# A change to a kernel

A Trainium2 kernel in Tile. Each change is traced through the code before it is run; then its result is given, and at the end why.

## The inputs

From the reference program:

~~~python
D_MODEL = 1024
BATCH = 1
SEQ = 256
DEPTH = 2
CHUNK = 64
Q_BLOCK = 128
D_MIX = D_MODEL
LRU_WIDTH = D_MIX // 2
LRU_BLOCKS = 8
LRU_BLOCK_W = LRU_WIDTH // LRU_BLOCKS
CONV_W = 4
RG_C = 8.0
ATTN_WIDTH = D_MIX - LRU_WIDTH
DIFF_HEADS = 4
DIFF_VDIM = ATTN_WIDTH // DIFF_HEADS
DIFF_DH = DIFF_VDIM // 2
ROPE_THETA = 10000.0
D_IN = 2 * LRU_WIDTH + 3 * ATTN_WIDTH
D_FF = 3 * D_MODEL
N_EXPERTS = 8
TOP_K = 2
N_DENSE = (DEPTH + 1) // 2
N_MOE = DEPTH // 2
EPS = 1e-6
MAX_OFFSET_CHUNKS = 64
kernel_name = 'hybrid_rglru_diffattn_moe_adaln'
~~~

The reference program's inputs, by name, type and shape:

~~~text
x: float32 [1, 256, 1024]
c: float32 [1, 1024]
positions: int32 [1, 256]
ada_w: float32 [2, 1024, 6144]
ada_b: float32 [2, 6144]
ln1_g: float32 [2, 1024]
ln2_g: float32 [2, 1024]
w_in: float32 [2, 1024, 2560]
conv_w: float32 [2, 4, 512]
conv_b: float32 [2, 512]
gate_a_w: float32 [2, 8, 64, 64]
gate_a_b: float32 [2, 512]
gate_x_w: float32 [2, 8, 64, 64]
gate_x_b: float32 [2, 512]
lru_lambda: float32 [2, 512]
lam_q1: float32 [2, 64]
lam_k1: float32 [2, 64]
lam_q2: float32 [2, 64]
lam_k2: float32 [2, 64]
subln_g: float32 [2, 128]
w_out: float32 [2, 1024, 1024]
ffn_w_gate: float32 [1, 1024, 3072]
ffn_w_up: float32 [1, 1024, 3072]
ffn_w_down: float32 [1, 3072, 1024]
moe_router: float32 [1, 1024, 8]
moe_w_gate: float32 [1, 8, 1024, 3072]
moe_w_up: float32 [1, 8, 1024, 3072]
moe_w_down: float32 [1, 8, 3072, 1024]
final_g: float32 [1024]
~~~

## The kernel

This version passes the check below. Parts that the changes do not touch are left out, as marked.

~~~python
import math
from contextlib import ExitStack
import numpy as np
import concourse.bass as bass
import concourse.tile as tile
from concourse import mybir
F32 = mybir.dt.float32
F32R = mybir.dt.float32r
I32 = mybir.dt.int32
U32 = mybir.dt.uint32
AF = mybir.ActivationFunctionType
ALU = mybir.AluOpType
AX = mybir.AxisListType
PSUM = bass.MemoryType.PSUM
P = 128
D = 1024
S = 256
NT = S // P
NK = D // P
L = 2
H = 4
NE = 8
DFF = 3072
NU = DFF // 512
EPS = 1e-6
SCALE = 64 ** -0.5
LINIT = [0.8 - 0.6 * math.exp(-0.3 * l) for l in range(L)]
RAW_BUFS = 10
RAW = 2048
PIECE = 1024
# ... lines 31 to 38 stand in the diff
LONG, MIDDLE = 3, 5
BIG = [p < LONG for p in PLACES]
MID = [LONG <= p < MIDDLE for p in PLACES]
HALF = P // 2
QUAD = P // 4
SLOTS = [P if b else HALF + QUAD * m for b, m in zip(BIG, MID)]
BASE = [sum(SLOTS[:j]) for j in range(NE)]
HI = 4
# ... lines 47 to 53 stand in the diff
START0 = [0, 2, 0, 2, 0, 2, 0, 0, 0]
ADA1 = [5, 1, 2]
FLIP, FLIP0, SILU, MUL, MUL0 = 3, 5, 3, 1, 2
BOTH = 0
# ... lines 58 to 62 left out
class Kernel:
    def __init__(self, ctx, tc, a):
        self.ctx, self.tc, self.nc, self.a = ctx, tc, tc.nc, a
        ctx.enter_context(tc.manual_schedule())
        self.const = ctx.enter_context(tc.tile_pool(name="const", bufs=1))
        self.core = ctx.enter_context(tc.tile_pool(name="core", bufs=1))
        self.rawp = ctx.enter_context(tc.tile_pool(name="rawp", bufs=RAW_BUFS))
        self.whp = ctx.enter_context(tc.tile_pool(name="whp", bufs=SPLIT_BUFS))
        self.wlp = ctx.enter_context(tc.tile_pool(name="wlp", bufs=SPLIT_BUFS))
        self.small = ctx.enter_context(tc.tile_pool(name="small", bufs=2))
        self.stream = []
# ... lines 74 to 81 left out
    def want(self, ap):
        self.stream += [[(lambda h=h: ap[h]), None] for h in range(2)]
    def split_at(self, i):
        return i < len(self.stream) and i not in self.whole
    def load(self, ap, pool=None, tag="raw", bufs=RAW_BUFS):
        t = (pool or self.rawp).tile([P, RAW], F32, tag=tag, name="raw", bufs=bufs)
        self.nc.sync.dma_start(t, ap)
# ... lines 89 to 108 stand in the diff
        for _ in range(n):
            c = self.spos * PIECE // RAW
            assert c in self.whole
            self.spos += RAW // PIECE
            if self.stream[c][1] is None:
                self.fetch()
            out.append([w.rearrange("p (a b) -> p a b", a=2) for w in self.stream[c][1]])
        return out
    def split_next(self, whole=True):
# ... lines 118 to 122 left out
        raw = self.stream[c][1][h // PIECE]
        wh = self.whp.tile([P, PIECE], F32R, tag="wh", name="wh")
        wl = self.wlp.tile([P, PIECE], F32R, tag="wl", name="wl")
# ... lines 126 to 133 left out
    def quarter(self, n):
        self.tick()
        self.refill()
        return self.piece(n)
# ... lines 138 to 145 left out
        for _ in range(n):
            self.nc.tensor.matmul(ps, lhsT=self.ones, rhs=self.ones, start=True, stop=True)
    def after(self, n, fn):
        self.later.append([n, fn])
# ... lines 150 to 159 left out
    def mm3(self, out, xh, xl, wh, wl, start, stop, w_stationary=False):
        mm = self.nc.tensor.matmul
        if w_stationary:
            mm(out, lhsT=wh, rhs=xh, start=start, stop=False)
            mm(out, lhsT=wh, rhs=xl, start=False, stop=False)
            mm(out, lhsT=wl, rhs=xh, start=False, stop=stop)
        else:
            mm(out, lhsT=xh, rhs=wh, start=start, stop=False)
            mm(out, lhsT=xh, rhs=wl, start=False, stop=False)
            mm(out, lhsT=xl, rhs=wh, start=False, stop=stop)
    def setup(self):
        nc, a, const = self.nc, self.a, self.const
# ... lines 172 to 176 left out
        work = self.work
# ... lines 178 to 195 left out
        first = [a["ada"][0, 0, q, h] for q in range(4) for h in range(2)]
# ... lines 197 to 204 left out
        self.rows = [self.mod_row(0, 0), None, None]
        self.ident = cst[:, C_ID:C_ID + P]
        self.tri = cst[:, C_TRI:C_TRI + P]
        self.iota = cst[:, C_IOTA:C_IOTA + P]
# ... lines 209 to 211 left out
        self.slots = cst[:, C_SLOTS:C_SLOTS + NE]
        self.base = cst[:, C_BASE:C_BASE + NE]
        self.tok = cst[:, C_TOK:C_TOK + NT]
# ... lines 215 to 280 left out
        row = pool.tile([P, 512], F32, tag=f"row{g}", name=f"row{g}")
# ... lines 282 to 286 left out
        ps = self.psum.tile([P, 512], F32, tag="ada", name="adaps")
# ... lines 288 to 293 left out
        nc.vector.tensor_tensor(row, ps, row, op=ALU.add)
# ... lines 295 to 297 left out
        ps = self.psum.tile([P, 256], F32, tag=bank, name="adaps")
# ... lines 299 to 308 left out
    def ada_sums(self, l, g, half, acc):
        nc = self.nc
        for i in range(NK if half is None else 4):
            raw = self.load(self.a["ada"][l, g, i // 2 + (0 if half is None else 2 * half), i % 2])
            for j in range(2):
                src = raw[:, j * 1024:(j + 1) * 1024]
# ... lines 315 to 322 left out
        ps = self.psum.tile([P, n], F32, tag=bank, name="adaps")
# ... lines 324 to 326 left out
        nc.vector.tensor_tensor(row, ps, row, op=ALU.add)
    def ada_quarters(self, row):
        nc = self.nc
        for q in range(4):
            ps = self.psum.tile([P, P], F32, tag="ada", name="adaps")
            for h in range(2):
                raw = self.ahead.pop(0)
# ... lines 334 to 345 left out
        cp = self.psum.tile([P, 4], F32, tag="tr", name="colps")
# ... lines 347 to 352 left out
    def first_cols(self, l, half):
        nc = self.nc
        row = self.rows[0]
        cp = self.psum.tile([P, 2, 4], F32, tag="tr", name="colps")
# ... lines 357 to 366 left out
    def mod_cols(self, row, w, name):
        nc = self.nc
        cp = self.psum.tile([P, 4, 4], F32, tag="tr", name="colps")
        for q in range(4):
            nc.tensor.matmul(cp[:, q, :], lhsT=row[:, q * P:(q + 1) * P], rhs=self.sel, start=True, stop=True)
        cols = self.small.tile([P, 2, 4], F32, tag=name, name=name, bufs=1)
        nc.vector.tensor_copy(cols, cp[:, :, 2 * w:2 * w + 2].rearrange("p q j -> p j q"))
        return cols.rearrange("p j q -> p (j q)")
    def scale_cols(self, l):
        nc = self.nc
        cp = self.psum.tile([P, 2, 4], F32, tag="tr", name="colps")
        for q in range(2):
            nc.tensor.matmul(cp[:, q, :], lhsT=self.rows[2][:, q * P:(q + 1) * P], rhs=self.sel, start=True, stop=True)
        g = self.small.tile([P, 4, 2], F32, tag="gain2", name="gain2", bufs=1)
# ... lines 381 to 388 stand in the diff
            for i in range(2):
                j = 2 * jj + i
# ... lines 391 to 396 stand in the diff
            gp = self.psum.tile([P, 512], F32, tag=banks, name="rowps")
            nc.tensor.matmul(gp, lhsT=self.sel[:, 2 * w + jj:2 * w + jj + 1].to_broadcast([P, P]), rhs=row, start=True, stop=True)
            nc.scalar.activation(out[:, jj * 512:(jj + 1) * 512], gp, AF.Copy, scale=scale)
    def rsqrt(self, ss, n, cnt, name):
        nc = self.nc
        v, y, u = [self.small.tile([P, cnt], F32, tag=name + w, name=name + w) for w in "vyu"]
# ... lines 403 to 435 left out
    def normed(self, t, y=None):
        if y is None:
            y, = self.inv_rms(t)
        xn = self.wide("xn")
        self.nc.vector.tensor_scalar(xn, self.x[:, t, :], y, self.RMS_FACTOR, op0=ALU.mult, op1=ALU.mult)
        return xn
    def wide(self, name):
        self.wides += 1
        return self.core.tile([P, D], F32, tag=f"xn{self.wides % 2}", name=name)
    def flip(self, banks, xn, t, b0):
        for n, ps in enumerate(banks):
# ... lines 447 to 451 left out
    def halves(self, name):
        return Halves([self.core.tile([P, 4, S], F32R, tag=f"{name}{i}", name=name) for i in range(2)])
    def modulate(self, hh, hl, b, ps, gain, shift, one=False):
# ... lines 455 to 462 left out
    def cut(self, hi, lo, src, act=False):
# ... lines 464 to 468 left out
        nc.vector.tensor_tensor(lo, src, hi.bitcast(F32), op=ALU.subtract)
    def proj_T(self, ps, hh, hl, ks):
        n = PIECE // 128 // len(ks)
        for m in range(0, 2, n):
            wh, wl = self.quarter(PIECE // 128)
# ... lines 474 to 483 left out
    def queries_keys(self, z, hh, hl, k):
        wh, wl = self.quarter(2)
        mm = self.nc.tensor.matmul
        tiles = [slice(t * P, (t + 1) * P) for t in range(NT)]
        for t, ts in enumerate(tiles):
            for x in (hh, hl):
                for i in range(2):
                    mm(z[i][t], lhsT=x[:, k, ts], rhs=wh[:, i, :], start=(k == 0 and x is hh), stop=False)
        for t, ts in enumerate(tiles):
            for i in range(2):
                mm(z[i][t], lhsT=hh[:, k, ts], rhs=wl[:, i, :], start=False, stop=(k == NK - 1))
    def columns(self, ps, xh, xl):
        for g in range(4):
            wh, wl = self.quarter(2)
            for t in range(len(ps)):
                ts = slice(t * P, (t + 1) * P)
# ... lines 500 to 505 stand in the diff
            n = i // 2
            for t in range(len(ps)):
                ts = slice(t * P, (t + 1) * P)
                for j in range(2):
                    b = i % 2 * 2 + j
                    self.mm3(ps[t][n], xh[:, b, ts], xl[:, b, ts], wh[:, j, :], wl[:, j, :],
                             first and b == 0, last and b == 3)
    def rows_by_token(self, ps, xh, xl, first, done, ahead=2):
# ... lines 514 to 516 left out
        for t in range(len(ps)):
            ts = slice(t * P, (t + 1) * P)
            for n in range(2):
                for b in range(4):
                    wh, wl = ws[2 * n + b // 2]
# ... lines 522 to 535 left out
    def by_head(self, w, t, out):
        tp = self.psum.tile([P, H, P], F32, tag="tr", name="qkT")
# ... lines 538 to 597 left out
        for ps in yps:
# ... lines 599 to 609 left out
        ps = [self.psum.tile([P, 2, S], F32, tag="s", name="sps") for _ in range(2)]
# ... lines 611 to 637 left out
        tp = self.psum.tile([P, 2, NT, P], F32, tag="tr", name="pT")
# ... lines 639 to 665 left out
        tp = self.psum.tile([P, H, P], F32, tag=("tr", "o0")[t], name="oT")
# ... lines 667 to 673 left out
        ns = slice(n * 512, (n + 1) * 512)
# ... lines 675 to 678 left out
    def glu_T(self, xh, xl):
        nc = self.nc
        hh = self.work.tile([P, 4, S], F32R, tag="fh", name="fh", bufs=2)
        hl = self.work.tile([P, 4, S], F32R, tag="fl", name="fl", bufs=2)
        sg = [self.work.tile([P, 2, S], F32, tag="sg", name="sg", bufs=2) for _ in range(2)]
        banks = []
# ... lines 685 to 699 left out
    def glu_unit(self, u, nt, xh, xl):
        nc = self.nc
        hh = self.work.tile([P, 4, nt * P], F32R, tag="fh", name="fh", bufs=2)
        hl = self.work.tile([P, 4, nt * P], F32R, tag="fl", name="fl", bufs=2)
# ... lines 704 to 715 left out
        def flip(t):
            tp = self.psum.tile([P, 4, P], F32, tag="tr", name="hT")
# ... lines 718 to 724 left out
    def down_unit(self, u, ps, hT):
        self.rows_of(ps, hT[0], hT[1], u == 0, u == NU - 1)
    def glu_half(self, eh):
        nc = self.nc
        hT = self.work.tile([P, 4, P], F32, tag="fh", name="hTs", bufs=2)
        sg = self.work.tile([P, 512], F32, tag="sg", name="sgs", bufs=2)
        pss = []
        for name in ("gps", "ups"):
# ... lines 733 to 742 left out
            if name == "gps":
                self.after(1, lambda: nc.scalar.activation(sg, pss[0], AF.Silu))
        def flip():
            tp = self.psum.tile([P, 4, P], F32, tag="tr", name="hTp")
            for b in range(4):
                nc.tensor.transpose(tp[:, b, :], sg[:, b * P:(b + 1) * P], self.ident)
            self.after(1, lambda: nc.scalar.activation(hT, tp, AF.Copy))
        self.after(1, lambda: nc.vector.tensor_tensor(sg, sg, pss[1], op=ALU.mult))
        self.after(3, flip)
# ... lines 752 to 763 stand in the diff
        hA = self.work.tile([P, 4, P], F32, tag="fh", name="hTm", bufs=2)
        hB = self.work.tile([P, 4, HALF], F32, tag="ef", name="hTm2", bufs=2)
        sA = self.work.tile([P, 512], F32, tag="sg", name="sgm", bufs=2)
        sB = self.work.tile([P, 512], F32, tag="fl", name="sgm2", bufs=2)
        gp, up, bp = [self.psum.tile([P, 512], F32, tag="gu", name=name) for name in ("gps", "ups", "bps")]
        q = lambda i: slice(i * QUAD, (i + 1) * QUAD)
        top = slice(HALF, P)
        def flip(out, src, rows, ident, w):
            tp = self.psum.tile([P, 4, w], F32, tag="tr", name="hTp")
# ... lines 773 to 775 left out
        for h in range(2):
# ... lines 777 to 790 left out
            for i in range(4):
# ... lines 792 to 794 left out
                for w in range(2):
                    for c in range(2):
                        nc.tensor.matmul(bp[q(2 * w + c), :], lhsT=eh[:, k, q(2)], rhs=ws[w][c][i // 2][:, i % 2, :],
                                         start=k == 0, stop=k == NK - 1)
        self.after(1, lambda: nc.scalar.activation(sB[top], bp[0:HALF], AF.Silu))
        self.after(1, lambda: flip(hA, sA, slice(0, P), self.ident, P))
        self.after(2, lambda: nc.vector.tensor_tensor(sB[top], sB[top], bp[top], op=ALU.mult))
        self.after(4, lambda: flip(hB, sB, top, self.ident[top, HALF:], HALF))
        return hA, hB
    def down_mid(self, i, y, hT):
# ... lines 805 to 824 stand in the diff
        first = len(self.stream)
        entry = lambda ap, i, h: [lambda: ap(i)[h], None]
        for i in range(4):
            if i < 3:
                for h in range(2):
                    for ap in (g, u):
                        self.stream += [entry(ap, 2 * i + c, h) for c in range(2)]
            if i > 0:
                self.stream += [entry(d, 2 * i - 2 + c, n) for c in range(2) for n in range(2)]
        self.whole |= set(range(first, len(self.stream)))
    def want_half(self, g, u, d):
        first = len(self.stream)
# ... lines 837 to 868 left out
    def mix_start(self, l, xn, setup=None):
# ... lines 870 to 877 left out
        hh, hl = self.halves("hh"), self.halves("hl")
# ... lines 879 to 882 left out
        banks = {}
# ... lines 884 to 942 left out
    def layer_mix(self, l, xn, setup=None):
        nc, after, T = self.nc, self.after, TICKS[l]
# ... lines 945 to 993 left out
            mh[i], ml[i] = [self.core.tile([P, 4, S], F32R, tag=f"{n}{i}", name=n) for n in ("hh", "hl")]
# ... lines 995 to 1004 left out
        hh, hl = self.mix_start(l, xn)
# ... lines 1006 to 1012 left out
        ps = [[self.psum.tile([P, 512], F32, tag="wo", name="wops") for _ in range(2)] for _ in range(NT)]
# ... lines 1014 to 1046 left out
        banks = self.flip_banks(4, "h")
# ... lines 1048 to 1051 left out
        banks, y, gate = self.mix_end(l, out)
        for _ in range(2):
# ... lines 1054 to 1059 left out
        hh, hl = self.halves("hh"), self.halves("hl")
# ... lines 1061 to 1069 left out
        ps = [[self.psum.tile([P, 512], F32, tag="acc", name="dps") for _ in range(2)] for _ in range(NT)]
        hT = None
# ... lines 1072 to 1078 left out
        rows = []
# ... lines 1080 to 1086 left out
        self.rows = rows + [self.mod_row(l + 1, 2)]
# ... lines 1088 to 1096 left out
    def route(self, out):
        nc, small = self.nc, self.small
        banks, y, gate2 = self.mix_end(L - 1, out)
# ... lines 1100 to 1130 left out
        for _ in range(HI):
# ... lines 1132 to 1143 left out
        def gates():
# ... lines 1145 to 1148 left out
            nc.vector.tensor_tensor(e, e, sm.to_broadcast([P, NT, 2]), op=ALU.mult)
            nc.vector.tensor_tensor(m, m, e[:, :, :, None].to_broadcast([P, NT, 2, NE]), op=ALU.mult)
            nc.vector.tensor_tensor(gate, m[:, :, 0, :], m[:, :, 1, :], op=ALU.add)
        self.after(4, gates)
        e = small.tile([P, NT, 2], F32, tag="tope", name="tope")
        nc.vector.tensor_tensor(e, top[:, :, 0:2], top[:, :, 0:1].to_broadcast([P, NT, 2]), op=ALU.subtract)
        rk = self.psum.tile([P, NT, NE], F32, tag="rk", name="rk")
        nc.tensor.matmul(rk[:, 0, :], lhsT=self.tri, rhs=mem[:, 0, :], start=True, stop=True)
        nc.tensor.matmul(rk[:, 1, :], lhsT=self.ones, rhs=mem[:, 0, :], start=True, stop=False)
# ... lines 1158 to 1164 stand in the diff
        self.spread(LISTS, self.sort(mem))
        return rank
    def keep(self, t, xn):
        self.nc.gpsimd.dma_start(self.rows_in[t * P:(t + 1) * P], xn)
    def sort(self, mem):
        nc, const = self.nc, self.const
        f = [self.small.tile([P, NE], F32, tag=f"sort{i}", name=f"sort{i}", bufs=1) for i in range(5)]
        cnt, key, place, cap, ef = f
        q = const.tile([P, NE, NE], F32, tag="order", name="order")
        self.eid = const.tile([P, NE], I32, tag="eid", name="eid")
        self.most = const.tile([P, 1], I32, tag="most", name="most")
        self.rankp, self.gatep, self.over = [const.tile([P, NT, NE], F32, tag=n, name=n)
# ... lines 1177 to 1179 left out
        js = lambda w: w[:, :, None].to_broadcast([P, NE, NE])
        all_ = self.psum.tile([P, NE], F32, tag="tr", name="all")
# ... lines 1182 to 1184 left out
        nc.vector.scalar_tensor_tensor(key, cnt, float(NE), self.tie, op0=ALU.mult, op1=ALU.add)
        nc.vector.tensor_tensor(tmp, ks(key), js(key), op=ALU.is_gt)
        nc.vector.tensor_reduce(place, tmp, axis=AX.X, op=ALU.add)
        nc.vector.tensor_tensor(q, js(self.places), ks(place), op=ALU.is_equal)
        nc.vector.tensor_tensor(tmp, q, ks(self.iota[:, 0:NE]), op=ALU.mult)
        nc.vector.tensor_reduce(ef, tmp, axis=AX.X, op=ALU.add)
        nc.vector.tensor_copy(self.eid, ef)
        yield
        for src, out in ((self.rank, self.rankp), (self.gate, self.gatep)):
            for t in range(NT):
# ... lines 1195 to 1200 stand in the diff
        nc.vector.tensor_scalar(cap, cap, float(QUAD), float(HALF), op0=ALU.mult, op1=ALU.add)
        nc.vector.tensor_tensor(self.over, self.rank, cap[:, None, :].to_broadcast([P, NT, NE]), op=ALU.subtract)
        nc.vector.tensor_tensor(cnt, cnt, cap, op=ALU.subtract)
# ... lines 1204 to 1223 stand in the diff
        nc.vector.scalar_tensor_tensor(ok, self.rankp, 0.5, ok, op0=ALU.is_gt, op1=ALU.mult)
        nc.vector.tensor_tensor(key, self.rankp, ts(self.base), op=ALU.add)
        nc.vector.tensor_tensor(key, key, ok, op=ALU.mult)
        top = self.small.tile([P, NT, 8], F32, tag="keys", name="keys", bufs=1)
# ... lines 1228 to 1230 left out
        self.mine = const.tile([P, 2, NT], F32, tag="mine", name="mine")
        self.where = const.tile([P, 2, NT], U32, tag="where", name="where")
# ... lines 1233 to 1248 left out
    def gather_first(self, xn):
        nc, work = self.nc, self.work
# ... lines 1251 to 1254 left out
        for b in range(0, NK, 2):
            ps = self.psum.tile([P, 2, P], F32, tag="h", name="gaps")
            for i in range(2):
                bs = slice((b + i) * P, (b + i + 1) * P)
                for t in range(NT):
                    nc.tensor.matmul(ps[:, i, :], lhsT=xn[t][:, bs], rhs=pl[:, t, :], start=t == 0, stop=t == 1)
            self.bring(0, outs, b, ps)
            self.split_rest()
        self.taken[0] = outs, None
# ... lines 1264 to 1271 stand in the diff
        for i in range(2):
            nc.scalar.activation(ef[:, i, :], ps[:, i, :], AF.Identity, scale=self.gain2[:, b + i:b + i + 1],
                                 bias=self.shift2[:, b + i:b + i + 1])
        if BIG[j]:
# ... lines 1276 to 1281 stand in the diff
            gx = self.core.tile([P, D], F32, tag=f"hh{n}", name="gx")
            nc.gpsimd.indirect_dma_start(gx[0:w], None, self.rows_in,
                                         bass.IndirectOffsetOnAxis(ap=self.tokens[0:w, j:j + 1], axis=0))
            got.append((gx, self.slot_tiles(j)))
        yield
        for (gx, outs), j in zip(got, js):
            w = SLOTS[j]
            pt = None
# ... lines 1290 to 1296 stand in the diff
                nc.scalar.activation(pt, tp, AF.Copy)
            for h in range(0, NK, 4):
                ps = self.psum.tile([P, 4, w], F32, tag="sc", name="gaps")
                for i in range(4):
                    nc.tensor.transpose(ps[:, i, :], gx[0:w, (h + i) * P:(h + i + 1) * P], self.ident[0:w, 0:w])
                yield
# ... lines 1303 to 1306 left out
    def store_big(self, j, y):
        nc = self.nc
        o = self.core.tile([P, D], F32, tag="xn0", name="yo")
        for n in range(2):
            ns = slice(n * 512, (n + 1) * 512)
            nc.vector.tensor_tensor(o[:, ns], y[n], self.g2[:, ns], op=ALU.mult)
            if n == 0:
                yield
        nc.gpsimd.dma_start(self.rows_out[BASE[j]:BASE[j] + P], o)
        yield
    def store_half(self, j, y):
        nc = self.nc
        o = self.core.tile([P, D], F32, tag="xn0", name="yo")
        self.store_part(j, y, o, 0)
# ... lines 1321 to 1330 stand in the diff
        o = self.core.tile([P, D], F32, tag="xn0", name="yo")
        odd = self.core.tile([P, 512], F32, tag="row2", name="yodd")
        q = lambda i: slice(i * QUAD, (i + 1) * QUAD)
        for n in range(2):
            nc.scalar.activation(odd[q(2 * n)], y[1][q(2 * n + 1)], AF.Copy)
        self.store_part(j, y[0], o, 0)
        yield
        for n in range(2):
# ... lines 1339 to 1345 stand in the diff
        nc = self.nc
# ... lines 1347 to 1354 stand in the diff
        yield
        for t in range(NT):
            for i in range(2):
                nc.vector.scalar_tensor_tensor(self.x[:, t, :], got[2 * t + i], self.mine[:, i, t:t + 1], self.x[:, t, :],
                                               op0=ALU.mult, op1=ALU.add)
                yield
# ... lines 1361 to 1369 stand in the diff
            for n in range(2):
                rows = slice(n * HALF, (n + 1) * HALF)
                ps = self.psum.tile([P, 512], F32, tag="sc4", name="scps")
                nc.tensor.matmul(ps, lhsT=pt[rows, t, :], rhs=yf[rows], start=True, stop=True)
                pss[n] = ps
            yield
            for n in range(2):
                ns = slice(n * 512, (n + 1) * 512)
# ... lines 1378 to 1381 left out
    def scatter(self, e, y, pt, gate):
        nc = self.nc
        for n in range(2):
            ns = slice(n * 512, (n + 1) * 512)
            yf = self.core.tile([P, 512], F32, tag="row2", name="yf")
            nc.vector.tensor_tensor(yf, y[n], self.g2[:, ns], op=ALU.mult)
            yield
            yy = self.core.tile([P, 2, 512], F32R, tag="xn0", name="yy")
# ... lines 1390 to 1395 left out
                ps = self.psum.tile([P, 512], F32, tag="sc", name="scps")
# ... lines 1397 to 1413 left out
    def experts(self, out):
        nc, a = self.nc, self.a
        self.work = self.moe
        self.junk = "sg"
        self.taken = {}
        rank = self.route(out)
        steps = self.gather_first(out)
        next(steps)
# ... lines 1422 to 1427 stand in the diff
            if j % 2 == 0 and not last:
                self.spread(GATHER, self.gather([i for i in (j + 1, j + 2) if i < NE]))
            if last:
                self.after(30, self.final_gain)
                self.after(40, self.sums_of_all)
                self.spread(COMBINE, self.combine())
            hT = None
            if BIG[j]:
                y = [self.psum.tile([P, 512], F32, tag="ye", name="yps") for _ in range(2)]
# ... lines 1437 to 1445 stand in the diff
                for i in range(3):
                    new = self.glu_mid(outs[0])
                    if hT is not None:
                        self.down_mid(i - 1, y, hT)
                    hT = new
                self.down_mid(2, y, hT)
                steps = self.store_mid(j, y)
            else:
                y = self.psum.tile([P, 512], F32, tag="ye", name="yps")
                for i in range(3):
# ... lines 1456 to 1458 left out
                    hT = new
# ... lines 1460 to 1462 left out
                steps = self.scatter_last(j, y, pt) if last else self.store_half(j, y)
            if not last:
                self.spread(STORE, steps)
        for _ in steps:
            pass
        self.final()
        self.overflow(self.gate)
    def overflow(self, gate):
# ... lines 1471 to 1477 stand in the diff
                self.stream_plain(e, 0, gate, xn)
            with tc.If(n > P):
                for e in range(NE):
                    self.stream_plain(e, P, gate, xn)
# ... lines 1482 to 1486 left out
    def stream_plain(self, e, base, gate, xn):
        nc, work, a = self.nc, self.work, self.a
        pl = work.tile([P, NT, P], F32, tag="pl", name="pl2", bufs=1)
        self.place(self.over, e, base, pl, slice(0, P))
        tp = self.psum.tile([P, NT, P], F32, tag="tr", name="plT2")
        for t in range(NT):
# ... lines 1493 to 1499 stand in the diff
                bs = slice((b + i) * P, (b + i + 1) * P)
                for t in range(NT):
                    nc.tensor.matmul(ps[:, i, :], lhsT=xn[t][:, bs], rhs=pl[:, t, :], start=t == 0, stop=t == 1)
            for i in range(4):
                nc.scalar.activation(ef[:, b + i, :], ps[:, i, :], AF.Identity,
                                     scale=self.gain2[:, b + i:b + i + 1], bias=self.shift2[:, b + i:b + i + 1])
        y = [self.psum.tile([P, 512], F32, tag="ye", name="yps2") for _ in range(2)]
        for u in range(NU):
            pss = []
            for w in ("mg", "mu"):
                raw = [self.load(a[w][e, u, h]).rearrange("p (k c) -> p k c", k=4) for h in range(2)]
                ps = self.psum.tile([P, 512], F32, tag="gu", name="gups2")
                for k in range(NK):
                    nc.tensor.matmul(ps, lhsT=ef[:, k, :], rhs=raw[k // 4][:, k % 4, :], start=(k == 0), stop=(k == NK - 1))
# ... lines 1514 to 1516 left out
            nc.vector.tensor_tensor(s, s, pss[1], op=ALU.mult)
            tp = self.psum.tile([P, 4, P], F32, tag="tr", name="hT2")
            for b in range(4):
# ... lines 1520 to 1535 stand in the diff
        self.after(25, lambda: self.mod_rows(self.fg, row, 0, "sc", self.RMS_FACTOR))
    def inv_rms_all(self):
        nc = self.nc
        v, y, u = [self.small.tile([P, NT], F32, tag=f"a{n}", name=n, bufs=1) for n in "vyu"]
        ss = self.all_ss
        nc.vector.scalar_tensor_tensor(v, ss[:, :, 0], D * EPS, ss[:, :, 1], op0=ALU.add, op1=ALU.add)
# ... lines 1542 to 1546 left out
    def final(self):
        nc = self.nc
        o = [[self.work.tile([P, 512], F32, tag=("fh", "fl")[n], name="o", bufs=2) for n in range(2)] for _ in range(NT)]
        for n in range(2):
            ns = slice(n * 512, (n + 1) * 512)
            nc.gpsimd.tensor_tensor(o[0][n], self.x[:, 0, ns], self.fg[:, ns], op=ALU.mult)
        y = self.inv_rms_all()
        for n in range(2):
            ns = slice(n * 512, (n + 1) * 512)
            for t in range(NT):
                if t == 0:
                    nc.scalar.activation(o[t][n], o[t][n], AF.Copy, scale=y[:, t:t + 1])
# ... lines 1559 to 1565 stand in the diff
            for c in range(5):
                self.want(a["win"][l, c])
            for c in (0, 1):
                self.want(a["wout"][l, c])
            if l == 0:
                self.want_glu(a["fg"], a["fu"], a["fd"])
            else:
                self.first = len(self.stream)
# ... lines 1574 to 1578 left out
        ps = self.ctx.enter_context(pool(name="psum", bufs=1, space=PSUM))
        self.psum = Banks(ps, dict(ada=[0], warm=[7], tr=[7], hm=[3, 4], z=[1, 2, 5, 6], x=[3, 4], y=[1, 2], s=[5, 6], lg=[3, 4],
                                   v=[3, 4], o0=[1], o1=[2], wo=[5, 3, 6, 4], row=[1, 2], row1=[2, 1], h=[3, 1, 5, 2],
                                   lps=[6, 4], rk=[6], gT=[6, 7, 5, 0], acc=[3, 4, 1, 2], sums=[5], gu=[0, 5, 6], ye=[1, 2],
                                   sc=[3, 4], sc4=[3, 4, 0, 5]))
        self.ss, self.all_ss = {}, None
        with pool(name="pre", bufs=1) as self.pre:
            for l in range(L):
                with pool(name="mix", bufs=1) as self.work:
                    setup = None
                    if l == 0:
                        xn = []
# ... lines 1591 to 1594 left out
                    xn = self.layer_mix(l, xn, setup)
                if l == 0:
                    with pool(name="dense", bufs=1) as self.work:
                        xn = self.dense(l, xn)
# ... lines 1599 to 1604 left out
        self.tiles = tiles
# ... lines 1606 to 1610 left out
class Banks:
    def __init__(self, pool, uses):
        self.pool, self.uses, self.at = pool, uses, {u: 0 for u in uses}
# ... lines 1614 to 1616 left out
    def tile(self, shape, dtype, tag, name):
        banks = self.uses[tag]
        b = banks[self.at[tag] % len(banks)]
        self.at[tag] += 1
        n = int(np.prod(shape[1:]))
        t = self.pool.tile([P, 512], dtype, tag=f"bank{b}", name=name, bufs=1)[:, :n]
        if len(shape) == 3:
            t = t.rearrange("p (a b) -> p a b", a=shape[1])
        if len(shape) == 4:
            t = t.rearrange("p (a b c) -> p a b c", a=shape[1], b=shape[2])
        return t
def layout(i):
# ... lines 1629 to 1645 left out
    cols = [1024 + np.arange(1024), np.arange(512), 512 + np.arange(512), 2048 + np.arange(512)]
    out = []
    for n, c in enumerate(cols):
# ... lines 1649 to 1651 left out
        else:
            w = W[:, :, c].reshape(L, NK, P, 4, P)
            out.append(f(w.transpose(0, 2, 1, 3, 4) if n == 3 else w.transpose(0, 2, 3, 1, 4)).reshape(L, P, 4096))
    r["win"] = f(np.stack(out, 1))
    rows = lambda w: f(np.moveaxis(w.reshape(w.shape[:-2] + (w.shape[-2] // 512, 4, P, 2, 512)), (-3, -2), (-4, -3))).reshape(
        w.shape[:-2] + (w.shape[-2] // 512, P, 4096))
    colsof = lambda w: f(np.moveaxis(w.reshape(w.shape[:-2] + (NK, P, NU, 512)), (-2, -3, -4), (-4, -3, -2))).reshape(
        w.shape[:-2] + (NU, P, 4096))
# ... lines 1660 to 1666 stand in the diff
    r["x"] = f(f(i["x"])[0].reshape(NT, P, D).transpose(1, 0, 2))
    r["ccol"] = f(f(i["c"])[0].reshape(NK, P).T)
    pos = f(i["positions"])[0]
    r["inv"] = f(np.broadcast_to((10000.0 ** (-np.arange(0, 64, 2) / 64)).astype(np.float32), (P, 32)))
    r["posc"] = f(pos.reshape(NT, P).T)
    r["pos"] = f(np.concatenate([np.broadcast_to(pos, (P, S)), pos.reshape(NT, P).T], 1))
# ... lines 1673 to 1721 left out
~~~

## The check

Each version is built for the chip and then run in the instruction-level simulator with its race detector on. The run must end, and the outputs must be finite and agree with the reference within bounds. A version can fail by a data race, a semaphore race, a deadlock, NaN or inf, wrong values, a read of memory that it has not written, or a refusal by the build. The simulator fills memory that was never written with NaN and refuses most reads of bytes that still belong to an earlier tile. Tile gives a tile its slot at its first write; tiles of one tag take their slots in the order in which the code first writes them, while other ready work may be reordered; a deadlock over slots is found when the kernel is built.

## Change 1, to the kernel above

~~~diff
--- before.py
+++ after.py
@@ -31,8 +31,8 @@
 SPLIT_BUFS = 4
 AHEAD = 3
 FIRST = [1, 9, 8]
-LISTS = [9, 3, 3, 2, 3]
-GATHER = [22, 12, 2, 3, 2, 3, 2]
+LISTS = [9, 3, 3]
+GATHER = [16, 4, 10, 12, 2, 3, 2, 3, 2]
 STORE = [1, 1, 2, 2]
 COMBINE = [6, 28, 1]
 PLACES = [0, 5, 1, 2, 6, 3, 4, 7]
@@ -47,7 +47,8 @@
 MORE = [0, 0, 0]
 START1 = [1, 0, 1]
 WARM = {"start": [0, 1, 3], "ffn": [1, 4, 7], "mix": [3, 3, 1], "logits": [0, 0], "rank": [3, 2]}
-GATE2 = 11
+GATE2 = 40
+ONCE = 3
 ORDER = 'cst x a posc a inv par w a a w a a pos w a lam a w'
 QPOS = 0
 ONE = 4
@@ -89,20 +90,22 @@
         return t
     def fetch(self):
         i, e = next((i, e) for i, e in enumerate(self.stream) if e[1] is None)
-        i -= self.first
-        more = i % (RAW_BUFS + 3) - RAW_BUFS if i >= 0 else -1
-        if more < 1:
-            t = self.load(e[0](), *((self.moe, "raw2", 1) if more == 0 else ()))
-            e[1] = [t[:, h:h + PIECE] for h in range(0, RAW, PIECE)]
+        k, n = i - self.first, RAW_BUFS + 3
+        if n <= k < n + ONCE:
+            tiles = [((self.moe, "eh1", 1), (self.moe, "eh2", 1)), ((self.moe, "el1", 1), (self.core, "hh1", 1)),
+                     ((self.core, "xn0", 1), (self.const, "g2", 1))][k - n]
         else:
-            if more == 1:
-                e[1] = [self.core.tile([P, PIECE], F32, tag=f"hl{h}", name="raw") for h in range(2)]
-            else:
-                e[1] = [self.moe.tile([P, PIECE], F32, tag="raw3", name="raw", bufs=1),
-                        self.core.tile([P, PIECE], F32, tag="xn1", name="raw")]
-            ap = e[0]()
-            for h, t in enumerate(e[1]):
-                self.nc.sync.dma_start(t, ap[:, h * PIECE:(h + 1) * PIECE])
+            k -= ONCE if k >= n else 0
+            slot = k % n - RAW_BUFS if k >= 0 else -1
+            if slot < 1:
+                t = self.load(e[0](), *((self.moe, "raw2", 1) if slot == 0 else ()))
+                e[1] = [t[:, h:h + PIECE] for h in range(0, RAW, PIECE)]
+                return
+            tiles = [((self.core, "hl0", 1), (self.core, "hl1", 1)), ((self.moe, "raw3", 1), (self.core, "xn1", 1))][slot - 1]
+        e[1] = [pool.tile([P, PIECE], F32, tag=tag, name="raw", bufs=bufs) for pool, tag, bufs in tiles]
+        ap = e[0]()
+        for h, t in enumerate(e[1]):
+            self.nc.sync.dma_start(t, ap[:, h * PIECE:(h + 1) * PIECE])
     def raws(self, n):
         assert not self.ready and self.spos * PIECE % RAW == 0
         out = []
@@ -381,8 +384,10 @@
         lng = self.par[:, l, Q_LN2:Q_LN2 + NK].rearrange("p (j q) -> p j q", j=4)
         nc.vector.scalar_tensor_tensor(g, cp.rearrange("p q j -> p j q"), 1.0, lng, op0=ALU.add, op1=ALU.mult)
         self.gain2 = g.rearrange("p j q -> p (j q)")
-    def second_gate(self, banks="row"):
-        nc = self.nc
+    def second_gate(self, banks="row", halves=False):
+        nc = self.nc
+        if halves:
+            self.g2h = self.moe.tile([P, 512], F32, tag="g2h", name="g2h")
         self.g2 = self.const.tile([P, D], F32, tag="g2", name="g2")
         for jj in range(2):
             gp = self.psum.tile([P, 2, 256], F32, tag=banks, name="rowps")
@@ -391,6 +396,9 @@
                 nc.tensor.matmul(gp[:, i, :], lhsT=self.sel[:, j:j + 1].to_broadcast([P, P]),
                                  rhs=self.rows[2][:, 256:], start=True, stop=True)
             nc.scalar.activation(self.g2[:, jj * 512:(jj + 1) * 512], gp, AF.Copy)
+            if halves:
+                rows = slice(jj * HALF, (jj + 1) * HALF)
+                nc.scalar.activation(self.g2h[rows], gp[rows].rearrange("p a b -> p (a b)"), AF.Copy)
     def mod_rows(self, out, row, w, banks="row", scale=1.0):
         nc = self.nc
         for jj in range(2):
@@ -500,6 +508,11 @@
                 for kk in range(2):
                     k = 2 * g + kk
                     self.mm3(ps[t], xh[:, k, ts], xl[:, k, ts], wh[:, kk, :], wl[:, kk, :], k == 0, k == NK - 1)
+    def rows_of_expert(self, ps, xh, xl, first, last):
+        for b in range(4):
+            wh, wl = self.quarter(2)
+            for n in range(2):
+                self.mm3(ps[n], xh[:, b, :], xl[:, b, :], wh[:, n, :], wl[:, n, :], first and b == 0, last and b == 3)
     def rows_of(self, ps, xh, xl, first, last):
         for i in range(4):
             wh, wl = self.quarter(2)
@@ -752,12 +765,13 @@
         return hT
     def down_half(self, i, y, hT):
         for c in range(2):
-            w = self.raws(2)
             for b in range(4):
+                if b % 2 == 0:
+                    w, = self.raws(1)
                 self.tick()
                 for n in range(2):
                     self.nc.tensor.matmul(y[n * HALF:(n + 1) * HALF, :], lhsT=hT[:, b, c * HALF:(c + 1) * HALF],
-                                          rhs=w[n][b // 2][:, b % 2, :], start=i == 0 and c == 0 and b == 0,
+                                          rhs=w[b % 2][:, n, :], start=i == 0 and c == 0 and b == 0,
                                           stop=i == 2 and c == 1 and b == 3)
     def glu_mid(self, eh):
         nc = self.nc
@@ -805,20 +819,21 @@
         hA, hB = hT
         q = lambda i: slice(i * QUAD, (i + 1) * QUAD)
         for c in range(2):
-            w = self.raws(2)
             first = i == 0 and c == 0
             last = i == 2 and c == 1
             def rest(bs):
                 for b in bs:
                     for n in range(2):
-                        self.nc.tensor.matmul(y[1][q(2 * n + b % 2), :], lhsT=hB[:, b, q(c)], rhs=w[n][b // 2][:, b % 2, :],
+                        self.nc.tensor.matmul(y[1][q(2 * n + b % 2), :], lhsT=hB[:, b, q(c)], rhs=w[b % 2][:, n, :],
                                               start=first and b < 2, stop=last and b > 1)
             for b in range(4):
+                if b % 2 == 0:
+                    w, = self.raws(1)
                 self.tick()
                 for n in range(2):
                     for s in range(2):
                         self.nc.tensor.matmul(y[0][q(2 * n + s), :], lhsT=hA[:, b, q(2 * c + s)],
-                                              rhs=w[n][b // 2][:, b % 2, :], start=first and b == 0, stop=last and b == 3)
+                                              rhs=w[b % 2][:, n, :], start=first and b == 0, stop=last and b == 3)
                 if b % 2 == 0:
                     rest((b, b + 1))
     def want_mid(self, g, u, d):
@@ -1158,7 +1173,7 @@
         nc.tensor.matmul(rk[:, 1, :], lhsT=self.tri, rhs=mem[:, 1, :], start=False, stop=True)
         self.warm(WARM["rank"][1])
         self.after(1, lambda: gate2(1))
-        self.after(GATE2, lambda: self.second_gate("sc"))
+        self.after(GATE2, lambda: self.second_gate("sc", True))
         rank = self.const.tile([P, NT, NE], F32, tag="rank", name="rank")
         nc.vector.scalar_tensor_tensor(rank, rk, 1.0, mem, op0=ALU.add, op1=ALU.mult)
         self.rank, self.gate = rank, gate
@@ -1195,6 +1210,10 @@
                 tmp = self.small.tile([P, NE, NE], F32, tag="sortq", name="sortq", bufs=1)
                 nc.vector.tensor_tensor(tmp, q, ks(src[:, t, :]), op=ALU.mult)
                 nc.vector.tensor_reduce(out[:, t, :], tmp, axis=AX.X, op=ALU.add)
+            if src is self.rank:
+                self.tokens = const.tile([P, NE], U32, tag="tokens", name="tokens")
+                self.rankm = const.tile([P, NT, NE], F32, tag="rankm", name="rankm")
+                nc.vector.tensor_scalar(self.rankm, out, -1.0, None, op0=ALU.add)
             yield
         nc.vector.tensor_scalar(cap, place, LONG - 0.5, None, op0=ALU.is_lt)
         nc.vector.scalar_tensor_tensor(cap, place, MIDDLE - 0.5, cap, op0=ALU.is_lt, op1=ALU.add)
@@ -1204,20 +1223,6 @@
         nc.vector.tensor_reduce(key[:, 0:1], cnt, axis=AX.X, op=ALU.max)
         nc.vector.tensor_scalar(key[:, 0:1], key[:, 0:1], 0.0, None, op0=ALU.max)
         nc.vector.tensor_copy(self.most, key[:, 0:1])
-        one = [self.core.tile([P, NE, P], F32, tag=f"hh{t}", name="one") for t in range(NT)]
-        rankm = self.small.tile([P, NT, NE], F32, tag="rankm", name="rankm", bufs=1)
-        nc.vector.tensor_scalar(rankm, self.rankp, -1.0, None, op0=ALU.add)
-        for t in range(NT):
-            nc.vector.tensor_tensor(one[t], self.iota[:, None, :].to_broadcast([P, NE, P]),
-                                    rankm[:, t, :, None].to_broadcast([P, NE, P]), op=ALU.is_equal)
-        yield
-        ps = self.psum.tile([P, NE], F32, tag="tr", name="tokps")
-        for j in range(1, NE):
-            for t in range(NT):
-                nc.tensor.matmul(ps[:, j:j + 1], lhsT=one[t][:, j, :], rhs=self.tok[:, t:t + 1], start=t == 0, stop=t == 1)
-        self.tokens = const.tile([P, NE], U32, tag="tokens", name="tokens")
-        nc.vector.tensor_copy(self.tokens[:, 1:], ps[:, 1:])
-        yield
         key, ok = [self.small.tile([P, NT, NE], F32, tag=f"key{i}", name="key", bufs=1) for i in range(2)]
         ts = lambda w: w[:, None, :].to_broadcast([P, NT, NE])
         nc.vector.tensor_tensor(ok, self.rankp, ts(self.slots), op=ALU.is_le)
@@ -1264,8 +1269,9 @@
         yield
     def slot_tiles(self, j):
         if BIG[j]:
-            return [self.work.tile([P, NK, P], F32R, tag=g, name=g, bufs=b) for g, b in (("eh", 3), ("el", 2))]
-        return [self.work.tile([P, NK, SLOTS[j]], F32, tag="eh", name="ef", bufs=3)]
+            tags = f"eh{j % 3}", f"el{sum(BIG[:j]) % 2}"
+            return [self.work.tile([P, NK, P], F32R, tag=tag, name=tag[:2], bufs=1) for tag in tags]
+        return [self.work.tile([P, NK, SLOTS[j]], F32, tag=f"eh{j % 3}", name="ef", bufs=1)]
     def bring(self, j, outs, b, ps):
         nc = self.nc
         ef = self.work.tile([P, 2, P], F32, tag="ef", name="ef", bufs=2) if BIG[j] else outs[0][:, b:b + 2, :]
@@ -1276,6 +1282,18 @@
             self.cut(outs[0][:, b:b + 2, :], outs[1][:, b:b + 2, :], ef, act=j > 1)
     def gather(self, js):
         nc, work = self.nc, self.work
+        one = self.core.tile([P, NT, len(js), P], F32, tag="hh0", name="one")
+        cols = slice(js[0], js[-1] + 1)
+        for t in range(NT):
+            nc.vector.tensor_tensor(one[:, t], self.iota[:, None, :].to_broadcast([P, len(js), P]),
+                                    self.rankm[:, t, cols, None].to_broadcast([P, len(js), P]), op=ALU.is_equal)
+        yield
+        ps = self.psum.tile([P, len(js)], F32, tag="sc", name="tokps")
+        for n in range(len(js)):
+            for t in range(NT):
+                nc.tensor.matmul(ps[:, n:n + 1], lhsT=one[:, t, n, :], rhs=self.tok[:, t:t + 1], start=t == 0, stop=t == 1)
+        nc.vector.tensor_copy(self.tokens[:, cols], ps)
+        yield
         got = []
         for n, j in enumerate(js):
             w = SLOTS[j]
@@ -1290,7 +1308,7 @@
             if j == NE - 1:
                 pl = work.tile([P, NT, P], F32, tag="pl", name="pl", bufs=1)
                 self.place_half(self.rankp, j, pl)
-                tp = self.psum.tile([P, NT, P], F32, tag="tr", name="plT")
+                tp = self.psum.tile([P, NT, P], F32, tag="sc", name="plT")
                 for t in range(NT):
                     nc.tensor.transpose(tp[:, t, :], pl[:, t, :], self.ident)
                 pt = work.tile([P, NT, P], F32, tag="pt", name="pt", bufs=1)
@@ -1321,10 +1339,10 @@
         yield
     def store_part(self, j, y, o, c):
         nc = self.nc
+        nc.vector.tensor_tensor(o[:, c:c + 512], y, self.g2h, op=ALU.mult)
         for n in range(2):
             rows = slice(n * HALF, (n + 1) * HALF)
             ns = slice(n * 512, (n + 1) * 512)
-            nc.vector.tensor_tensor(o[rows, c:c + 512], y[rows], self.g2[rows, ns], op=ALU.mult)
             nc.gpsimd.dma_start(self.rows_out[BASE[j]:BASE[j] + HALF, ns], o[rows, c:c + 512])
     def store_mid(self, j, y):
         nc = self.nc
@@ -1339,7 +1357,7 @@
             ns = slice(n * 512, (n + 1) * 512)
             rows = q(2 * n)
             nc.vector.tensor_tensor(odd[rows], y[1][rows], odd[rows], op=ALU.add)
-            nc.vector.tensor_tensor(o[rows, 512:], odd[rows], self.g2[rows, ns], op=ALU.mult)
+            nc.vector.tensor_tensor(o[rows, 512:], odd[rows], self.g2h[rows], op=ALU.mult)
             nc.gpsimd.dma_start(self.rows_out[BASE[j] + HALF:BASE[j] + HALF + QUAD, ns], o[rows, 512:])
             yield
     def combine(self):
@@ -1347,8 +1365,8 @@
         got = []
         for t in range(NT):
             for i in range(2):
-                pool, tag, bufs = (self.work, "el", 2) if t else (self.core, f"hh{i}", None)
-                w = pool.tile([P, D], F32, tag=tag, name="yrow", **({"bufs": bufs} if bufs else {}))
+                pool, tag = (self.work, f"el{i}") if t else (self.core, f"hh{i}")
+                w = pool.tile([P, D], F32, tag=tag, name="yrow")
                 nc.gpsimd.indirect_dma_start(w, None, self.rows_out,
                                              bass.IndirectOffsetOnAxis(ap=self.where[:, i, t:t + 1], axis=0))
                 got.append(w)
@@ -1361,9 +1379,7 @@
     def scatter_last(self, j, y, pt):
         nc = self.nc
         yf = self.core.tile([P, 512], F32, tag="row2", name="yf")
-        for n in range(2):
-            rows = slice(n * HALF, (n + 1) * HALF)
-            nc.vector.tensor_tensor(yf[rows], y[rows], self.g2[rows, n * 512:(n + 1) * 512], op=ALU.mult)
+        nc.vector.tensor_tensor(yf, y, self.g2h, op=ALU.mult)
         yield
         pss = {}
         for t in range(NT):
@@ -1422,6 +1438,8 @@
         self.split_rest()
         self.spread(FIRST, steps)
         self.tick()
+        while sum(e[1] is not None for e in self.stream[self.first:]) < RAW_BUFS + 3 + ONCE:
+            self.fetch()
         for j in range(NE):
             outs, pt = self.taken[j]
             last = j + 1 == NE
@@ -1437,9 +1455,9 @@
                 for u in range(NU):
                     new = self.glu_unit(u, 1, *outs)
                     if hT is not None:
-                        self.down_unit(u - 1, [y], hT)
+                        self.rows_of_expert(y, *hT, u == 1, False)
                     hT = new
-                self.down_unit(NU - 1, [y], hT)
+                self.rows_of_expert(y, *hT, False, True)
                 steps = self.store_big(j, y)
             elif MID[j]:
                 y = [self.psum.tile([P, 512], F32, tag="ye", name="yps") for _ in range(2)]
@@ -1471,7 +1489,7 @@
         nc, tc, a = self.nc, self.tc, self.a
         n = nc.values_load(self.most[0:1, 0:1])
         with tc.If(n > 0):
-            xn = [self.work.tile([P, D], F32, tag="eh", name="xn2", bufs=3) for _ in range(NT)]
+            xn = [self.work.tile([P, D], F32, tag=f"eh{t}", name="xn2") for t in range(NT)]
             for t in range(NT):
                 nc.sync.dma_start(xn[t], self.rows_in[t * P:(t + 1) * P])
             for e in range(NE):
@@ -1493,7 +1511,7 @@
             nc.tensor.transpose(tp[:, t, :], pl[:, t, :], self.ident)
         pt = work.tile([P, NT, P], F32R, tag="pt", name="pt2", bufs=1)
         nc.scalar.activation(pt, tp, AF.Copy)
-        ef = work.tile([P, NK, P], F32, tag="el", name="ef2", bufs=2)
+        ef = work.tile([P, NK, P], F32, tag=f"el{e % 2}", name="ef2")
         for b in range(0, NK, 4):
             ps = self.psum.tile([P, 4, P], F32, tag="sc", name="gaps2")
             for i in range(4):
@@ -1520,16 +1538,16 @@
                 nc.tensor.transpose(tp[:, b, :], s[:, b * P:(b + 1) * P], self.ident)
             hT = work.tile([P, 4, P], F32, tag="fh", name="fh2", bufs=2)
             nc.scalar.activation(hT, tp, AF.Copy)
-            raw = [self.load(a["md"][e, u, h]).rearrange("p (b n) -> p b n", b=4) for h in range(2)]
+            raw = [self.load(a["md"][e, u, h]).rearrange("p (b n c) -> p b n c", b=2, n=2) for h in range(2)]
             for n in range(2):
                 for b in range(4):
-                    nc.tensor.matmul(y[n], lhsT=hT[:, b, :], rhs=raw[n][:, b, :],
+                    nc.tensor.matmul(y[n], lhsT=hT[:, b, :], rhs=raw[b // 2][:, b % 2, n, :],
                                      start=(u == 0 and b == 0), stop=(u == NU - 1 and b == 3))
         for _ in self.scatter(e, y, pt, gate):
             pass
     def final_gain(self):
         nc = self.nc
-        self.fg = self.work.tile([P, D], F32, tag="eh", name="fg", bufs=3)
+        self.fg = self.work.tile([P, D], F32, tag="eh2", name="fg")
         row = self.core.tile([P, 512], F32, tag="row2", name="frow")
         nc.gpsimd.memset(row, 0.0)
         nc.gpsimd.dma_start(row[0:P // 2:32], self.a["final_g"])
@@ -1559,7 +1577,7 @@
                 else:
                     nc.vector.scalar_tensor_tensor(o[t][n], self.x[:, t, ns], y[:, t:t + 1], self.fg[:, ns],
                                                    op0=ALU.mult, op1=ALU.mult)
-                nc.sync.dma_start(self.a["out"][:, t, ns], o[t][n])
+                (nc.sync, nc.scalar)[n].dma_start(self.a["out"][:, t, ns], o[t][n])
     def build(self):
         a, tc = self.a, self.tc
         for l in range(L):
@@ -1660,7 +1678,7 @@
     r["wout"] = rows(f(i["w_out"]))
     both = lambda w: f(w.reshape(2, 4, P, NU, 4, P).transpose(3, 2, 0, 4, 1, 5)).reshape(NU, P, 4096)
     r["fg"], r["fu"], r["fd"] = both(f(i["ffn_w_gate"])[0]), both(f(i["ffn_w_up"])[0]), rows(f(i["ffn_w_down"])[0])
-    r["mg"], r["mu"], r["md"] = colsof(f(i["moe_w_gate"])[0]), colsof(f(i["moe_w_up"])[0]), rows(f(i["moe_w_down"])[0])
+    r["mg"], r["mu"], r["md"] = colsof(f(i["moe_w_gate"])[0]), colsof(f(i["moe_w_up"])[0]), f(i["moe_w_down"])[0].reshape(NE, NU, 4, P, D).transpose(0, 1, 3, 2, 4).reshape(NE, NU, P, 4096)
     for n in ("ada", "win", "wout", "fg", "fu", "fd", "mg", "mu", "md"):
         r[n] = f(np.moveaxis(r[n].reshape(r[n].shape[:-1] + (2, RAW)), -2, -3))
     r["rout"] = f(f(i["moe_router"])[0].reshape(NK, P, NE).transpose(1, 0, 2))
~~~

### Trace

1. Hunks in order.
- `LISTS` drops two delays, `GATHER` gains two, `GATE2` goes from 11 to 40, and `ONCE` = 3 is new.
- `fetch`: three extra entries, once, in `eh1`/`eh2`, `el1`/`hh1`, `xn0`/`g2`.
- `second_gate`: extra tile `g2h`, [P, 512] in moe.
- `rows_of_expert`, `down_half`, `down_mid`, overflow and the host's `md`: new row order of the down weight.
- `sort`: `one`/`tokens` move into `gather`; `rankm` moves to const.
- `slot_tiles`: rotating `eh`/`el` becomes named tags; combine, overflow and `final_gain` follow.
- `store_part`, `store_mid`, `scatter_last`: multiply by `g2h`.
- `plT` moves from bank use `tr` to `sc`; half the output DMAs move to `nc.scalar`.

2. `fetch` numbering. `n` = 13. Entries k = 0..9 go to `raw`, 10 to `raw2`, 11 to `hl0`/`hl1`, 12 to `raw3`/`xn1`, as before. k = 13, 14, 15 take the new tiles. k = 16 becomes 13, slot −10, `raw`, in the slot of entry 0. k = 26 becomes 23, slot 0, `raw2`, after entry 10. The ring resumes without a gap. Each new tile is 1024 fp32, 4096 bytes, which fits tags holding [P, 8, 128] or [P, 1024] tiles. The DMA is issued from SP between HBM and SBUF, which is legal.

3. Does a once-only tile land on live data? Pieces are half entries: 26 in `eh1`, 27 in `eh2`, 28 in `el1`, 29 in `hh1`, 30 in `xn0`, 31 in `g2`. The `while` runs after `self.tick()`. Expert 0 needs `self.taken[0]` at once, and `gather_first` sets it after its matmuls on `xn[t]`, so the reads of `xn0` are already written in the code. `hh1` was used in `sort` by `one`, which is removed. Old `g2` belonged to layer 0's dense part. Tile orders the remaining readers before the new write. `refill` is left out, but `xn1` (entry 12) already lived under the same condition.

4. Does the next user of each tile come after its piece is split? Expert 0 makes 12 pieces per unit (4 gate, 4 up, 4 down), one tick each: 72 ticks. Piece 31 is taken on the 32nd quarter, and split earlier with `AHEAD = 3`. `second_gate` writes `g2` at 40 ticks from `route`; the printed code between shows one tick, so around quarter 39. The first read of `self.g2` is `store_big(0)`, after quarter 72. The `g2` order holds.

5. `gather([1, 2])`: steps at ticks 16, 20, 30, 42. At 16 `one` is written in `hh0`, which holds no piece. At 30 `gx` for n = 1 writes `hh1`, which holds piece 29. By then 29 quarters are taken, through piece 28, and the splits run three ahead, so the split of 29 precedes it. Were it later, GpSimd's DMA would wait for that split, which closes no cycle only if the split does not depend on that DMA, directly or through what stands ahead of it on its engine; the unseen split body need not be settled given the count. `slot_tiles(1)` and `slot_tiles(2)` are first written at 42 or later, after pieces 26 to 28. No cycle here.

6. Bank use `sc` = [3, 4]. Can `second_gate("sc", True)` interleave with a gather bank that awaits its reader behind a `yield`? `tokps` at tick 20 is read in the same step. The first transposes behind a `yield` come at 42. `second_gate` comes at about 39 from the spread, and takes two banks, each read at once. So it falls before 42. `plT` exists only when `j == NE - 1`, where `gather([7])` runs alone; it is copied at once. This closes.

7. `rankm` and `tokens`. `sort` makes them in the step that handles `src is self.rank`, delay 9 + 3 = 12 from `route`. The gather reads `rankm` at 16 from a later start. Python names exist and the bytes of `rankm` are written; `tokens` is written by the gather at 20, before its read at 30. `sort` loses two yields and two delays, `gather` gains two of each, so the schedule lists agree in count. `cols` is slice(1,3), (3,5), (5,7), (7,8): contiguous, covering 1..7. `one` is [P, 2, len, P], at most 2048 bytes against 4096 in `hh0`. `gx` reuses `hh0` after the matmuls read `one`. `tokens[:, cols]` gets the same sums as before; column 0 is neither written nor read. Within `tokps` each group finishes (t = 0, 1) before the next column's starts, so the zero-region clear that the Trainium skill's PSUM page describes destroys no open group.

8. `g2h`. `gp` of pass jj has column half jj in every partition. `g2h[rows]` with rows 0–63 takes half 0, and 64–127 half 1. Out and in start at the same partition, PSUM read by ScalarE: legal. `store_part` wants row half n to carry columns n: y rows `n * HALF` do. `store_mid` uses q(0) and q(2), rows 0–31 and 64–95, halves 0 and 1: equal to the old `g2[rows, ns]`. `y` is the one PSUM input of the multiply and `g2h` is in SBUF. In `store_mid` both SBUF inputs start in the same quadrant, so the page's hang condition is absent. All 128 rows are written, so no NaN read.

9. `md`. Host: reshape to (NE, NU, 4, P, D), transposed to [.., P, 4, D]. The final split into 2048 makes half h hold blocks b = 2h, 2h+1, each 1024 wide. One piece is one b, viewed as (n, 512). `rows_of_expert` takes four pieces b = 0..3, using `wh[:, n, :]` against `xh[:, b, :]`: right. Flags: call with u = 1 starts at b = 0; the last call stops at b = 3. `fd` and `wout` keep `rows`, and dense keeps `down_unit`.

10. `down_half`/`down_mid`: `w, = self.raws(1)` at b = 0 and 2 takes half b/2; `w[b % 2][:, n, :]` is block b, column half n. `want_mid` queues n = 0, 1 for each c, which is the half order. In `down_mid`, `rest((b, b + 1))` runs at even b with the current `w`, covering both blocks of that entry. `last and b > 1` is unchanged. Overflow: `raw[b // 2][:, b % 2, n, :]` agrees.

11. Tags. j = 0: eh0/el0; 1: eh1; 2: eh2/el1; 3: eh0/el0; 4: eh1; 5: eh2; 6: eh0; 7: eh1. `sum(BIG[:j]) % 2` gives 0, 1, 0 for j = 0, 2, 3. Tile j+3 is filled during expert j+1 or j+2, after expert j's reads: j = 3 is brought during expert 2, j = 6 during 4 or 5. Expert 4's and 7's fills of eh1 follow experts 1 and 4. Combine takes el0 and el1 in expert 7, long after expert 3; `fg` takes eh2 after expert 5; overflow takes eh0 and eh1 and leaves `fg` alone.

12. Remaining. Space grows by `g2h`, 2 KiB, while the small `rankm` moves from `small` to const; the total cannot be formed. Output DMAs from ScalarE's queue are HWDGE, and write disjoint column halves `ns`. A later gather finishes before its expert: 42 plus some twenty ticks against the 72 of expert 0; the tail delays are partly unseen.

13. No fault followed through. The riskiest new access is piece 31 in `g2`, closed by `GATE2 = 40` lying after its split and before `store_big`; next is `gx` in `hh1` at tick 30, closed by `AHEAD = 3`. The residual risk lies in the unseen `refill` and `spread` and the space total. The forecast is a pass.

Verdict before the run: it passes the check (chance of passing: 80 in 100).

### Result

The version passed the check. It also gave the right result on a Trainium2 chip.

## Why change 1 passed

A near version deadlocked:

~~~text
DeadlockException: Deadlock detected!
Tile tokps_5248 (needed by I-5249, InstMatmult from kernel.py::1294) is waiting for a slot of tag 'bank7' of pool 'psum' (bufs=1); all of that tag's slots are held by hT_5233.
Tile wh_5270 (needed by I-5272, InstActivation from kernel.py::129) is waiting for a slot of tag 'wh' (without tag= or offset=, a tile's tag is its name) of pool 'whp' (bufs=4); all of that tag's slots are held by wh_5213, wh_5223, wh_5238, wh_5256.
Tile raw_5693 (needed by I-5695, InstDMACopy from kernel.py::108) is waiting for a slot of tag 'hl0' of pool 'core' (bufs=1); all of that tag's slots are held by raw_4934.
[cut]
~~~

From that version to this one:

~~~diff
--- before.py
+++ after.py
@@ -1289,5 +1289,5 @@
                                     self.rankm[:, t, cols, None].to_broadcast([P, len(js), P]), op=ALU.is_equal)
         yield
-        ps = self.psum.tile([P, len(js)], F32, tag="tr", name="tokps")
+        ps = self.psum.tile([P, len(js)], F32, tag="sc", name="tokps")
         for n in range(len(js)):
             for t in range(NT):
@@ -1309,5 +1309,5 @@
                 pl = work.tile([P, NT, P], F32, tag="pl", name="pl", bufs=1)
                 self.place_half(self.rankp, j, pl)
-                tp = self.psum.tile([P, NT, P], F32, tag="tr", name="plT")
+                tp = self.psum.tile([P, NT, P], F32, tag="sc", name="plT")
                 for t in range(NT):
                     nc.tensor.transpose(tp[:, t, :], pl[:, t, :], self.ident)
~~~

The easiest place to break is `tokps` in `gather`: its matmuls run at a spread step, among the current expert's own matmuls. In the near version it used `tag="tr"`, which `Banks` maps to bank 7 alone. `glu_unit`'s `flip` takes the same bank for `hT`, and the message says `tokps_5248` waits for `bank7`, held by `hT_5233`.

The message also shows `wh_5270`, needed by an InstActivation, waiting while four `wh` tiles hold all slots. The likely cycle: a reader of `hT` on VectorE stands behind the copy of `tokps` to `self.tokens[:, cols]`, which waits for the `tokps` matmul, and the matmuls that free `wh` stand behind the `tokps` matmul on TensorE. The message does not name these two links, and `flip`'s reader is left out; in `glu_half` the like reader is put off by `self.after(1, ...)`.

Here `tokps` takes `tag="sc"`, banks 3 and 4, outside `tr`, `gu` and `ye`. Its copy to `self.tokens[:, cols]` follows in the same step. `gather`'s own `sc` transposes come later, and `second_gate("sc", True)` reads each bank at once.

The rule comes from the check's text and the message: with `bufs=1`, a slot must be freed before the next tile of its tag is written, and a cycle is found at the build. `bufs=1` per bank is in the code.

The trace in hindsight. The forecast was right, but the real risk was only partly found. Step 6 came nearest: it looked at `tokps` on `sc`, and the bank is what differs from the near version. It did not ask what `tr` would have met, and step 13 names piece 31 in `g2` and `gx` in `hh1` as riskiest; the run points to `tokps`'s bank.

Step 12, "42 plus some twenty ticks", is not supported by the printed list: the delays after 42 are 2, 3, 2, 3, 2, which sum to 12, ending at 54, and what `spread` does past the end of a list is left out. The step also sets later gathers against the 72 ticks of expert 0, though `gather([5, 6])` runs during expert 4 and `gather([7])` during expert 6, whose ticks are not all printed.

Steps 3 to 5 rested on left-out `refill`, `spread` and tick lines; step 10 closed `down_half` by `want_mid`, while `want_half` is left out. The pass settles the doubts over `refill`, `spread` and space for this version only.

To carry over. When a change moves a PSUM tile into a step spread among other matmuls, list the uses that map to its bank, and check whether one can be open with its reader still to come when the new tile is first written.
